# Input transposes shared between the vector and scalar engines, rotary set-up moved earlier, final statistics matmuls reordered

A Trainium2 kernel in raw Bass, reviewed for correctness before it was run.

## The reference

~~~python
import math
import jax, jax.numpy as jnp
from jax import lax
import numpy as np
D_MODEL = 1024
BATCH = 1
SEQ = 512
DEPTH = 2
N_MEM = 256
D_MIX = D_MODEL
D_DIFF = D_MIX // 2
N_DIFF_HEADS = 4
DIFF_V_DIM = D_DIFF // N_DIFF_HEADS
DIFF_QK_DIM = DIFF_V_DIM // 2
ROPE_DIM = DIFF_QK_DIM // 4
ROPE_THETA = 500000.0
D_GMLP = D_MIX - D_DIFF
N_GMLP_GROUPS = 4
GMLP_GROUP_DIM = D_GMLP // N_GMLP_GROUPS
CHUNK = 128
Q_BLOCK = 128
N_CROSS_HEADS = 4
CROSS_HEAD_DIM = D_MODEL // N_CROSS_HEADS
D_FF = ((8 * D_MODEL // 3 + 255) // 256) * 256
D_IN = 3 * D_DIFF + 2 * D_GMLP
NORM_EPS = 1e-6
NEG_INF = -1e30
kernel_name = 'hybrid_diffattn_gmlp_macaron'
def rms_norm(x, g):
    xf = x.astype(jnp.float32)
    y = xf * lax.rsqrt(jnp.mean(xf * xf, axis=-1, keepdims=True) + NORM_EPS)
    return (y * g.astype(jnp.float32)).astype(x.dtype)
def layer_norm(x, g, b):
    xf = x.astype(jnp.float32)
    mu = jnp.mean(xf, axis=-1, keepdims=True)
    xc = xf - mu
    y = xc * lax.rsqrt(jnp.mean(xc * xc, axis=-1, keepdims=True) + NORM_EPS)
    return (y * g.astype(jnp.float32) + b.astype(jnp.float32)).astype(x.dtype)
def swiglu(x, wgu, wd):
    gate, up = jnp.split(x @ wgu, 2, axis=-1)
    return (jax.nn.silu(gate) * up) @ wd
def rope_tables(positions):
    inv_freq = 1.0 / (ROPE_THETA ** (jnp.arange(0, ROPE_DIM, 2, dtype=jnp.float32) / ROPE_DIM))
    ang = positions.astype(jnp.float32)[..., None] * inv_freq
    return jnp.cos(ang), jnp.sin(ang)
def partial_rope(t, cos, sin):
    c = cos[:, :, None, None, :].astype(t.dtype)
    s = sin[:, :, None, None, :].astype(t.dtype)
    half = ROPE_DIM // 2
    t1 = t[..., :half]
    t2 = t[..., half:ROPE_DIM]
    return jnp.concatenate([t1 * c - t2 * s, t2 * c + t1 * s, t[..., ROPE_DIM:]], axis=-1)
def diff_attention(q, k, v, lam):
    b, s = q.shape[0], q.shape[1]
    nb = s // Q_BLOCK
    k1 = k[..., 0, :].transpose(0, 2, 1, 3)
    k2 = k[..., 1, :].transpose(0, 2, 1, 3)
    vh = v.transpose(0, 2, 1, 3)
    qb = (q * (DIFF_QK_DIM ** -0.5)).reshape(b, nb, Q_BLOCK, N_DIFF_HEADS, 2, DIFF_QK_DIM)
    qb = qb.transpose(1, 0, 3, 4, 2, 5)
    key_pos = jnp.arange(s)
    lam32 = lam.astype(jnp.float32)
    def one_block(args):
        qblk, start = args
        q_pos = start + jnp.arange(Q_BLOCK)
        causal = key_pos[None, :] <= q_pos[:, None]
        s1 = jnp.einsum('bhqd,bhkd->bhqk', qblk[:, :, 0], k1).astype(jnp.float32)
        s2 = jnp.einsum('bhqd,bhkd->bhqk', qblk[:, :, 1], k2).astype(jnp.float32)
        p1 = jax.nn.softmax(jnp.where(causal, s1, NEG_INF), axis=-1)
        p2 = jax.nn.softmax(jnp.where(causal, s2, NEG_INF), axis=-1)
        w = (p1 - lam32 * p2).astype(vh.dtype)
        return jnp.einsum('bhqk,bhkd->bhqd', w, vh)
    out = lax.map(one_block, (qb, jnp.arange(nb) * Q_BLOCK))
    return out.transpose(1, 0, 3, 2, 4).reshape(b, s, N_DIFF_HEADS, DIFF_V_DIM)
def chunked_spatial_gating(u, v, ws, bs, ln_g, ln_b):
    b, s = u.shape[0], u.shape[1]
    vn = layer_norm(v, ln_g, ln_b)
    vc = vn.reshape(b, s // CHUNK, CHUNK, N_GMLP_GROUPS, GMLP_GROUP_DIM)
    causal = jnp.tril(jnp.ones((CHUNK, CHUNK), dtype=bool))
    w = jnp.where(causal[None], ws, 0)
    mixed = jnp.einsum('gts,bnsgc->bntgc', w, vc) + bs.T[None, None, :, :, None]
    return (u * mixed.reshape(b, s, N_GMLP_GROUPS, GMLP_GROUP_DIM)).reshape(b, s, D_GMLP)
def cross_attention(hn, mem_n, wq, wkv, wo):
    b, s = hn.shape[0], hn.shape[1]
    m = mem_n.shape[1]
    q = (hn @ wq).reshape(b, s, N_CROSS_HEADS, CROSS_HEAD_DIM)
    kv = (mem_n @ wkv).reshape(b, m, 2, N_CROSS_HEADS, CROSS_HEAD_DIM)
    sc = jnp.einsum('bshd,bmhd->bhsm', q, kv[:, :, 0]).astype(jnp.float32) * (CROSS_HEAD_DIM ** -0.5)
    p = jax.nn.softmax(sc, axis=-1).astype(hn.dtype)
    o = jnp.einsum('bhsm,bmhd->bshd', p, kv[:, :, 1]).reshape(b, s, D_MODEL)
    return o @ wo
def setup_inputs(seed: int = 0) -> dict:
    key = jax.random.key(seed)
    ks = jax.random.split(key, 32)
    f32 = jnp.float32
    def nrm(k, shape, fan_in):
        return jax.random.normal(k, shape, f32) * (fan_in ** -0.5)
    def gain(k, shape):
        return 1.0 + 0.02 * jax.random.normal(k, shape, f32)
    L = DEPTH
    return {
        'x': jax.random.normal(ks[0], (BATCH, SEQ, D_MODEL), f32),
        'mem': jax.random.normal(ks[1], (BATCH, N_MEM, D_MODEL), f32),
        'positions': jnp.broadcast_to(jnp.arange(SEQ, dtype=jnp.int32)[None, :], (BATCH, SEQ)),
        'ffn1_norm': gain(ks[2], (L, D_MODEL)),
        'ffn1_wgu': nrm(ks[3], (L, D_MODEL, 2 * D_FF), D_MODEL),
        'ffn1_wd': nrm(ks[4], (L, D_FF, D_MODEL), D_FF),
        'mix_norm': gain(ks[5], (L, D_MODEL)),
        'w_in': nrm(ks[6], (L, D_MODEL, D_IN), D_MODEL),
        'lam_q1': 0.1 * jax.random.normal(ks[7], (L, DIFF_QK_DIM), f32),
        'lam_k1': 0.1 * jax.random.normal(ks[8], (L, DIFF_QK_DIM), f32),
        'lam_q2': 0.1 * jax.random.normal(ks[9], (L, DIFF_QK_DIM), f32),
        'lam_k2': 0.1 * jax.random.normal(ks[10], (L, DIFF_QK_DIM), f32),
        'subln': gain(ks[11], (L, DIFF_V_DIM)),
        'gmlp_ln_g': gain(ks[12], (L, N_GMLP_GROUPS, GMLP_GROUP_DIM)),
        'gmlp_ln_b': 0.02 * jax.random.normal(ks[13], (L, N_GMLP_GROUPS, GMLP_GROUP_DIM), f32),
        'gmlp_ws': nrm(ks[14], (L, N_GMLP_GROUPS, CHUNK, CHUNK), CHUNK),
        'gmlp_bs': gain(ks[15], (L, N_GMLP_GROUPS, CHUNK)),
        'w_out': nrm(ks[16], (L, D_MIX, D_MODEL), D_MIX),
        'cross_norm': gain(ks[17], (L, D_MODEL)),
        'mem_norm': gain(ks[18], (L, D_MODEL)),
        'cross_wq': nrm(ks[19], (L, D_MODEL, D_MODEL), D_MODEL),
        'cross_wkv': nrm(ks[20], (L, D_MODEL, 2 * D_MODEL), D_MODEL),
        'cross_wo': nrm(ks[21], (L, D_MODEL, D_MODEL), D_MODEL),
        'ffn2_norm': gain(ks[22], (L, D_MODEL)),
        'ffn2_wgu': nrm(ks[23], (L, D_MODEL, 2 * D_FF), D_MODEL),
        'ffn2_wd': nrm(ks[24], (L, D_FF, D_MODEL), D_FF),
        'final_norm': gain(ks[25], (D_MODEL,)),
    }
def reference(x, mem, positions, ffn1_norm, ffn1_wgu, ffn1_wd, mix_norm, w_in,
              lam_q1, lam_k1, lam_q2, lam_k2, subln, gmlp_ln_g, gmlp_ln_b, gmlp_ws,
              gmlp_bs, w_out, cross_norm, mem_norm, cross_wq, cross_wkv, cross_wo,
              ffn2_norm, ffn2_wgu, ffn2_wd, final_norm):
    b, s = x.shape[0], x.shape[1]
    cos, sin = rope_tables(positions)
    h = x
    for i in range(DEPTH):
        h = h + 0.5 * swiglu(rms_norm(h, ffn1_norm[i]), ffn1_wgu[i], ffn1_wd[i])
        hn = rms_norm(h, mix_norm[i])
        proj = hn @ w_in[i]
        q, k, v, gu, gv = jnp.split(
            proj, [D_DIFF, 2 * D_DIFF, 3 * D_DIFF, 3 * D_DIFF + D_GMLP], axis=-1)
        q = partial_rope(q.reshape(b, s, N_DIFF_HEADS, 2, DIFF_QK_DIM), cos, sin)
        k = partial_rope(k.reshape(b, s, N_DIFF_HEADS, 2, DIFF_QK_DIM), cos, sin)
        v = v.reshape(b, s, N_DIFF_HEADS, DIFF_V_DIM)
        lam_init = 0.8 - 0.6 * math.exp(-0.3 * i)
        lam = (jnp.exp(jnp.sum(lam_q1[i].astype(jnp.float32) * lam_k1[i].astype(jnp.float32)))
               - jnp.exp(jnp.sum(lam_q2[i].astype(jnp.float32) * lam_k2[i].astype(jnp.float32)))
               + lam_init)
        attn = diff_attention(q, k, v, lam)
        attn = (rms_norm(attn, subln[i]) * (1.0 - lam_init)).reshape(b, s, D_DIFF)
        gu = jax.nn.gelu(gu, approximate=False).reshape(b, s, N_GMLP_GROUPS, GMLP_GROUP_DIM)
        gv = jax.nn.gelu(gv, approximate=False).reshape(b, s, N_GMLP_GROUPS, GMLP_GROUP_DIM)
        gm = chunked_spatial_gating(gu, gv, gmlp_ws[i], gmlp_bs[i], gmlp_ln_g[i], gmlp_ln_b[i])
        h = h + jnp.concatenate([attn, gm], axis=-1) @ w_out[i]
        h = h + cross_attention(rms_norm(h, cross_norm[i]), rms_norm(mem, mem_norm[i]),
                                cross_wq[i], cross_wkv[i], cross_wo[i])
        h = h + 0.5 * swiglu(rms_norm(h, ffn2_norm[i]), ffn2_wgu[i], ffn2_wd[i])
    return rms_norm(h, final_norm)
_drawn_inputs = setup_inputs
def setup_inputs(seed=0):
    import zlib
    import numpy as np
    out = dict(_drawn_inputs(seed))
    spreads = {}
    factors = {'ffn1_norm': 4.313,
     'lam_q2': 5.189,
     'subln': 4.606,
     'gmlp_ln_g': 8.0,
     'gmlp_ln_b': 8.0,
     'gmlp_bs': 5.954,
     'cross_norm': 8.0,
     'mem_norm': 8.0,
     'ffn2_norm': 6.488,
     'final_norm': 2.816}
    for name, (base, spread) in spreads.items():
        noise = np.random.default_rng([zlib.crc32(name.encode()), seed]).standard_normal(out[name].shape)
        drawn = base * np.exp(spread * noise) if base else spread * noise
        out[name] = __import__('jax').numpy.asarray(drawn.astype(out[name].dtype))
    for name, factor in factors.items():
        out[name] = (out[name] * factor).astype(out[name].dtype)
    return out
~~~

## The kernel before

This version passed the check below.

Parts that the change does not touch are left out, as marked.

~~~python
import math
from contextlib import ExitStack
import numpy as np
import concourse.bass as bass
from concourse import mybir
P = 128
D = 1024
S = 512
M = 256
LAYERS = 2
FF = 2816
KT = D // P
ST = S // P
MT = M // P
HT = FF // P
HK = HT // 2
HEADS = 4
HALF = 8
EPS = 1e-6
QK_SCALE = 64.0 ** -0.5
CROSS_SCALE = 256.0 ** -0.5
NEG = -1e30
UP1 = 0
GV = UP1 + 20
QQ = GV + 2
KK = QQ + 2
GU = KK + 2
VV = GU + 2
CK = VV + 2
CV = CK + 4
WO = CV + 4
WQ = WO + 4
CO = WQ + 4
UP2 = CO + 4
UNITS = UP2 + 20
assert UNITS % 2 == 0
STAGES = 4
BULK = 168 * 128
G_FFN1, G_FINAL, G_MIX, G_CROSS, G_FFN2, G_MEM, G_SUBLN = 0, 16, 24, 40, 56, 72, 88
HS = S // 2
FAST = 18
WHOLE = HT - FAST
CHUNKS = 8
FFN_UNITS = 20
# ... lines 45 to 57 left out
FFN_ORDER = ffn_order()
FFN_AT = {name: n for n, name in enumerate(name for name in FFN_ORDER if name[0] != "S")}
# ... lines 60 to 62 left out
def gap_products(n):
# ... lines 64 to 67 left out
    else:
        i = 8 * ((n - 4) % 3)
        gaps = [[divmod(i + a, 3) for a in range(*ab)] for ab in ((0, 3), (3, 6), (6, 8))]
    return (1 if n < 4 else 2 + (n - 4) // 3), gaps
def gap_ends(n, gap):
    c, gaps = gap_products(n)
    return c, [m for m, t in gaps[gap] if t == len(chunk_tiles(c)) - 1]
def macaron_kernel(nc, x, mem, positions, ffn1_norm, ffn1_wgu, ffn1_wd, mix_norm, w_in,
# ... lines 76 to 81 left out
    ALU = mybir.AluOpType
    ACT = mybir.ActivationFunctionType
    AX = mybir.AxisListType
    ds = bass.ds
    ctx = ExitStack()
    with ctx:
        def sem(name):
            return ctx.enter_context(nc.semaphore(name))
# ... lines 90 to 154 left out
        G = sb("G", [P, 2, S], f32, aux_at)
        U = sb("U", [P, 2, S], f32, aux_at + 4 * K1)
# ... lines 157 to 215 left out
        FIN_BANK = (0, 2, 4, 6)
        STAT_BANK, STAT_COL = FIN_BANK[2] + 1, 3 * P
        ps = ctx.enter_context(nc.psum_tensor("ps", [P, 8, 512], f32))
# ... lines 219 to 235 left out
        w_used = sem("w_used")
        x_turned = sem("x_turned")
        mem_sq_ready = sem("mem_sq_ready")
        mem_ms_ready = sem("mem_ms_ready")
# ... lines 240 to 243 left out
        mem_turned = sem("mem_turned")
        h_ready = sem("h_ready")
        hn_rounded = sem("hn_rounded")
        hn_ready = sem("hn_ready")
# ... lines 248 to 353 left out
        CHAIN = ST * 4 + 2 * ST + ST + 16 * 3 + HEADS * 2 + 1 + 2 * HEADS
        def unit_no(L, u, i=0, per=2):
            return L * UNITS + u + per * i
        def used(L, u, i=0, per=2):
            return unit_no(L, u, i, per) + 3
        def tile_no(L, stage, m):
            return KT + (L * STAGES + stage) * KT + m + 1
        def hn_no(L, stage, t):
# ... lines 362 to 405 left out
        def _(sp):
# ... lines 407 to 427 left out
            def ffn_loads(L, up, wgu, wd):
                F = 2 * L + (up == UP2)
# ... lines 430 to 481 left out
        def _(pool):
# ... lines 483 to 505 left out
            def stage_sums(L, stage, stats_before):
# ... lines 507 to 511 left out
                for m in range(KT):
                    if (L, stage, m) != (LAYERS - 1, 3, KT - 1):
                        add_square(tile_no(L, stage, m) - KT, sum_no(L, stage, m) - 1, m % 2)
            for L in range(0, LAYERS):
                inverse_rms(L * 4 + 1)
# ... lines 517 to 543 left out
        def _(act):
# ... lines 545 to 563 left out
            def round_tile(no, m, gcol):
                act.wait_ge(h_ready, no)
                act.activation(hn_hi[:, slice(m, m + 1), :], h[:, slice(m, m + 1), :], ACT.Copy,
                               scale=gains[:, slice(gcol, gcol + 1)]).then_inc(hn_rounded, 1)
            def square_tile(m, b, sum_before):
                if sum_before > 0:
                    act.wait_ge(sum_ready, sum_before)
                act.activation(tmp[:, b:b + 1, :], h[:, slice(m, m + 1), :], ACT.Square).then_inc(sq_ready, 1)
            def copy_rb(n, bank):
                act.wait_ge(rb_done, n)
                act.activation(rb[:, :], ps[:, bank, :], ACT.Copy).then_inc(rb_ready, 1)
            def round_masks():
                act.wait_ge(setup_pool, 6)
                act.wait_ge(setup_dve, 1)
                up, down = slice(0, 64), slice(64, P)
                act.activation(mask_r[up, 0, :], rb[up, 0:P], ACT.Copy)
                act.activation(mask_r[down, 0, :], rb[down, P:2 * P], ACT.Copy)
                act.activation(mask_r[up, 1, :], rb[up, 2 * P:3 * P], ACT.Copy)
                act.activation(mask_r[down, 1, :], rb[down, 0:P], ACT.Copy)
                act.activation(pick_r[up, 0, up], ident[up, up], ACT.Copy)
                act.activation(pick_r[down, 0, up], ident[down, down], ACT.Copy)
                act.activation(pick_r[up, 1, down], ident[up, up], ACT.Copy)
                act.activation(pick_r[down, 1, down], ident[down, down], ACT.Copy).then_inc(setup_act, 1)
            def first_unit(n):
                act.wait_ge(first_loaded[n], 32)
                act.activation(unit_quarter(w_hi, n), unit_quarter(raw, n), ACT.Copy)\
                   .then_inc((half_rounded, half_rounded, half_rounded, w_rounded)[n], 1)
            def square_input(t):
                act.wait_ge(x_loaded[t], 16)
                if t:
                    act.wait_ge(x_squared, t)
                act.activation(tmp[:, 0:2, :], x_in[:, t, :].rearrange("p (a c) -> p a c", c=S), ACT.Square,
                               accum_out=xsq[:, t:t + 1]).then_inc(x_squared, 1)
            square_input(0)
            square_input(1)
            act.wait_ge(setup_dve, HALF + 2)
            round_tile(KT, 0, 0)
            round_tile(KT, 1, 1)
            first_unit(0)
            round_tile(KT, 2, 2)
            round_tile(KT, 3, 3)
            first_unit(1)
            round_tile(KT, 4, 4)
            round_tile(KT, 5, 5)
            square_input(2)
            first_unit(2)
            first_unit(3)
            round_tile(KT, 6, 6)
            round_tile(KT, 7, 7)
            square_input(3)
            round_unit(0, 1)
            round_masks()
            def late_setup():
                act.wait_ge(lam_sums_ready, 1)
                act.activation(lam_s[:, :, :], lam_s[:, :, :], ACT.Exp).then_inc(setup_act, 1)
                act.wait_ge(angles_ready, 1)
                for c in range(2):
                    for n in range(2):
                        act.activation(rope[:, :, c, n * HALF:(n + 1) * HALF], ang[:, 2 - c, :, :], ACT.Sin)\
                           .then_inc(setup_act, 1)
            def ffn(L, f, up, stage, rb_no, gain, next_gain, next_unit):
                F = 2 * L + f
                base = unit_no(L, up)
                at_first = (L, f) == (0, 0)
                def wait_raw(kind, i):
                    u = up + FFN_AT[kind, i]
                    act.wait_ge(w_loaded[u % 2], 32 * (L * (UNITS // 2) + u // 2 + 1))
                    return u
                def pair_scaled(k):
                    if k >= 2:
                        act.wait_ge(t_made, F * 12 + 3 * (k - 1))
                    for b in range(2):
                        last = act.activation(tb[:, k % 2, b, :], h[:, k + 4 * b, :], ACT.Copy,
                                              scale=gains[:, gain + k + 4 * b:gain + k + 4 * b + 1])
                    last.then_inc(t_scaled, 1)
                def pair_rounded(k):
                    act.wait_ge(t_made, F * 12 + 3 * k + 3)
                    act.activation(t_hi[:, k, :, :], t_raw[:, k, :, :], ACT.Copy).then_inc(t_rounded, 1)
                def slot_round(kind, i, slot, size):
                    u = wait_raw(kind, i)
                    act.activation(w_hi[:, slot, 0:size], raw[:, u % 2, 0:size], ACT.Copy).then_inc(w_rounded, 1)
                def whole_silu(i):
                    act.wait_ge(n_gated, whole_no(F, i))
# ... lines 647 to 808 left out
                for m in range(KT):
                    if m == 2 and not final:
                        round_next(0)
                    if m == 4 and not final and f == 0:
                        round_next(1)
                    no = tile_no(L, stage, m)
                    if final:
                        act.wait_ge(h_ready, no)
                    else:
                        round_tile(no, m, L * KT + next_gain + m)
                    square_tile(m, m % 2, sum_no(L, stage, m) - 2)
                if not final and f == 1:
                    round_next(1)
            for L in range(0, LAYERS):
                ffn(L, 0, UP1, 0, L * 3 + 1, L * KT + G_FFN1, G_MIX, GV)
                act.wait_ge(hn_ready, hn_no(L, 1, KT - 1))
                for t in range(MT):
                    act.dma_start(mem_in[:, t, :], mem[0, t * P:(t + 1) * P, :]).then_inc(mem_loaded, 16)
                act.dma_start(wsr[:, :, :], gmlp_ws[slice(L, L + 1)].rearrange("o g t s -> (o t) g s")).then_inc(small_loaded, 16)
                def load_vector(dst, src):
                    act.dma_start(dst[:, :], src[slice(L, L + 1)].rearrange("o g c -> o (g c)").to_broadcast([P, HEADS * P]))\
                       .then_inc(small_loaded, 16)
                load_vector(ln_g, gmlp_ln_g)
                load_vector(ln_b, gmlp_ln_b)
                round_unit(L, QQ)
                act.wait_ge(stat_done, L * 4 + 1)
                load_vector(bs_b, gmlp_bs)
                round_unit(L, QQ + 1)
                act.wait_ge(w_used, used(L, GV + 1))
                act.wait_ge(r_ready, L * 4 + 2)
                for t in range(ST):
                    act.activation(k_tok[:, t, :], ps[:, t, :], ACT.Gelu, scale=rtok[:, t:t + 1])\
                       .then_inc(gelu_ready, 1)
                for t in range(MT):
                    if t:
                        act.wait_ge(mem_sq_ready, L * 2 + t)
                    else:
                        act.wait_ge(mem_loaded, L * 32 + 32)
                    act.activation(tmp[:, 0:2, :], mem_in[:, t, :].rearrange("p (a c) -> p a c", c=S), ACT.Square,
                                   accum_out=mss[:, 0, t:t + 1]).then_inc(mem_sq_ready, 1)
                round_unit(L, KK)
                for t in range(ST):
                    act.wait_ge(vn_final, L * 4 + t + 1)
                    act.activation(gm_hi[:, :, t * P:(t + 1) * P],
                                   k_tok[:, t, :].rearrange("p (g c) -> p g c", c=P), ACT.Copy)\
                       .then_inc(vn_rounded, 1)
                round_unit(L, KK + 1)
                if L == 0:
                    late_setup()
                act.wait_ge(w_used, used(L, QQ + 1))
                for t in range(ST):
                    act.activation(q_tok[:, t, :], ps[:, 4 + t, :], ACT.Copy, scale=rtok[:, t:t + 1])\
                       .then_inc(qk_copied, 1)
                round_unit(L, GU)
                copy_rb(L * 3 + 2, 4)
                act.wait_ge(ws_turned, L + 1)
                act.activation(wsT_hi[:, :, :], ps[:, 5, :].rearrange("p (g c) -> p g c", c=P), ACT.Copy)\
                   .then_inc(wsT_rounded, 1)
                round_unit(L, GU + 1)
                act.wait_ge(w_used, used(L, KK + 1))
                act.wait_ge(vn_ready, L * 4 + 4)
                for t in range(ST):
                    act.activation(k_tok[:, t, :], ps[:, t, :], ACT.Copy, scale=rtok[:, t:t + 1])\
                       .then_inc(qk_copied, 1)
                def gelu_gu(half):
                    act.wait_ge(gu_scaled, L * 2 + half + 1)
                    act.activation(gu[:, 2 * half:2 * half + 2, :], gu[:, 2 * half:2 * half + 2, :], ACT.Gelu)\
                       .then_inc(gu_ready, 1)
                def round_turned(n, dst):
                    act.wait_ge(qk_turned, L * 8 + n + 1)
                    t = n % ST
                    act.activation(dst[:, :, t * P:(t + 1) * P],
                                   ps[:, t, :].rearrange("p (g c) -> p g c", c=P), ACT.Copy)\
                       .then_inc(qkT_rounded, 1)
                round_unit(L, VV)
                gelu_gu(0)
                for t in range(ST):
                    round_turned(t, qT_hi)
                round_unit(L, VV + 1)
                gelu_gu(1)
                for t in range(ST):
                    round_turned(ST + t, kT_hi)
# ... lines 891 to 927 left out
                def exponentials(s):
                    qb, b = s % 4, s % 2
                    N = (qb + 1) * P
# ... lines 931 to 944 left out
                for s in range(22):
# ... lines 946 to 955 left out
                    if s >= 5:
                        hd, part = divmod(s - 5, 4)
                        if part == 0 and hd < 4:
                            act.wait_ge(pv_done, L * 4 + hd + 1)
# ... lines 960 to 968 left out
                def projected(stage, u, gcol):
                    for t in range(4):
                        if t < 3:
                            round_unit(L, u + t + 2)
                        for b in range(2):
                            round_tile(tile_no(L, stage, 2 * t + b), 2 * t + b, L * KT + gcol + 2 * t + b)
                        if t == 3:
                            round_unit(L, u + t + 2)
# ... lines 977 to 1024 left out
        def _(dve):
# ... lines 1026 to 1034 left out
                    dve.wait_ge(w_rounded, unit_no(L, u) + 1)
                z = 1024
                c = slice(half * z, (half + 1) * z)
                last = dve.tensor_tensor(out=w_lo[:, s, c], in0=raw[:, s, c], in1=w_hi[:, s, c].bitcast(f32),
                                         op=ALU.subtract)
                if half == 1:
                    last.then_inc(w_split, 1)
            def add_tile(products, m, bank, factor):
                dve.wait_ge(w_used, products)
                dve.scalar_tensor_tensor(out=h[:, slice(m, m + 1), :], in0=ps[:, bank:bank + 1, :], scalar=factor,
                                         in1=h[:, slice(m, m + 1), :], op0=ALU.mult, op1=ALU.add).then_inc(h_ready, 1)
            def low_tile(no, m, gcol):
                dve.wait_ge(hn_rounded, no)
                dve.scalar_tensor_tensor(out=hn_lo[:, slice(m, m + 1), :], in0=h[:, slice(m, m + 1), :],
                                         scalar=gains[:, slice(gcol, gcol + 1)],
                                         in1=hn_hi[:, slice(m, m + 1), :].bitcast(f32),
                                         op0=ALU.mult, op1=ALU.subtract).then_inc(hn_ready, 1)
            def mean_square(n, bank, col=0):
                dve.wait_ge(stat_done, n - 1)
                dve.tensor_scalar(msq[:, :], ps[:, bank, col:col + ST], 1.0 / D, EPS, ALU.mult, ALU.add)\
                   .then_inc(ms_ready, 1)
            done = [0]
            def setup(ins):
                done[0] += 1
                ins.then_inc(setup_dve, 1)
                dve.wait_ge(setup_dve, done[0])
            setup(dve.memset(pick_r[:, :, :].bitcast(f32), 0.0))
            dve.memset(msh[:, :], 0.0).then_inc(w_split, 2)
            dve.memset(rh[:, :], 0.0).then_inc(w_used, 2)
            dve.memset(ratio[:, :], 0.0).then_inc(w_loaded[0], 32)
            inv = (1.0 / np.power(np.float32(500000.0), np.arange(0, 16, 2, dtype=np.float32) / np.float32(16))).astype(np.float32)
            for j in range(HALF):
                setup(dve.memset(invf[:, j:j + 1], float(inv[j])))
            for n in range(2 * ST):
                t, c = divmod(n, 2)
                if n == 2:
                    dve.wait_ge(setup_pe, 1)
                    dve.tensor_copy(gains[:, 0:LAYERS * KT], ps[:, 7, 0:LAYERS * KT]).then_inc(setup_dve, 1)
                dve.wait_ge(x_turned, n + 1)
                dve.tensor_copy(h[:, 4 * c:4 * c + 4, t * P:(t + 1) * P],
                                ps[:, n % 6, :].rearrange("p (k c) -> p k c", c=P)).then_inc(h_ready, 1)
            done[0] += 1
            low_tile(1, 0, 0)
            low_tile(2, 1, 1)
            dve.wait_ge(pos_loaded, 16)
            setup(dve.tensor_copy(pos_f[:, :], pos_i[:, :]))
            low_tile(3, 2, 2)
            low_tile(4, 3, 3)
            dve.wait_ge(half_rounded, 2)
            dve.tensor_tensor(out=unit_half(w_lo, 0), in0=unit_half(raw, 0), in1=unit_half(w_hi, 0).bitcast(f32),
                              op=ALU.subtract).then_inc(half_split, 1)
            dve.wait_ge(setup_pe, 2)
            setup(dve.tensor_copy(gains[:, LAYERS * KT:], ps[:, 6, LAYERS * KT:90]))
            low_tile(5, 4, 4)
            low_tile(6, 5, 5)
            dve.wait_ge(w_rounded, 1)
            dve.tensor_tensor(out=unit_half(w_lo, 1), in0=unit_half(raw, 1), in1=unit_half(w_hi, 1).bitcast(f32),
                              op=ALU.subtract).then_inc(w_split, 1)
            low_tile(7, 6, 6)
            low_tile(8, 7, 7)
            dve.wait_ge(x_squared, ST)
            dve.tensor_scalar(msq[:, :], xsq[:, :], 1.0 / D, EPS, ALU.mult, ALU.add).then_inc(ms_ready, 1)
            dve.wait_ge(setup_pe, 3)
            setup(dve.tensor_copy(pos_t[:, :], ps[:, 7, LAYERS * KT:LAYERS * KT + ST]))
            dve.wait_ge(lam_loaded, 16 * 4)
            for n in range(2):
                setup(dve.tensor_tensor(out=lam_pr[:, n, :, :],
                                        in0=lam_in[:, 2 * n, :].rearrange("p (l d) -> p l d", d=64),
                                        in1=lam_in[:, 2 * n + 1, :].rearrange("p (l d) -> p l d", d=64), op=ALU.mult))
            dve.tensor_reduce(lam_s[:, :, :], lam_pr[:, :, :, :], AX.X, ALU.add).then_inc(lam_sums_ready, 1)
            split_unit(0, 1)
            def angles():
                for t in range(ST):
                    setup(dve.tensor_scalar(ang[:, 0, t, :], invf[:, :], pos_t[:, t:t + 1], None, ALU.mult))
                magic = float(1.5 * 2 ** 23)
                setup(dve.tensor_scalar(ang[:, 1, :, :], ang[:, 0, :, :], 1.0 / (2 * math.pi), None, ALU.mult))
                setup(dve.tensor_scalar(ang[:, 1, :, :], ang[:, 1, :, :], magic, None, ALU.add))
                setup(dve.tensor_scalar(ang[:, 1, :, :], ang[:, 1, :, :], -magic, None, ALU.add))
                c1 = 6.28125
                c2 = float(round((2 * math.pi - c1) * 2 ** 20) / 2 ** 20)
                c3 = 2 * math.pi - c1 - c2
                for c in (c1, c2, c3):
                    setup(dve.scalar_tensor_tensor(out=ang[:, 0, :, :], in0=ang[:, 1, :, :], scalar=-c,
                                                   in1=ang[:, 0, :, :], op0=ALU.mult, op1=ALU.add))
                setup(dve.tensor_scalar(ang[:, 1, :, :], ang[:, 0, :, :], 3.1415925, -3.1415925, ALU.min, ALU.max))
                setup(dve.tensor_scalar(ang[:, 2, :, :], ang[:, 1, :, :], -1.0, None, ALU.mult))
                setup(dve.tensor_tensor(out=ang[:, 2, :, :], in0=ang[:, 2, :, :], in1=ang[:, 1, :, :], op=ALU.max))
                dve.tensor_scalar(ang[:, 2, :, :], ang[:, 2, :, :], -1.0, math.pi / 2, ALU.mult, ALU.add)\
                   .then_inc(angles_ready, 1)
            def head_gains():
                for l in range(LAYERS):
                    setup(dve.tensor_scalar(gsub[:, l:l + 1], gains[:, G_SUBLN + l:G_SUBLN + l + 1],
                                            1.0 - (0.8 - 0.6 * math.exp(-0.3 * l)), None, ALU.mult))
                dve.wait_ge(setup_act, 2)
                setup(dve.tensor_tensor(out=neg_lam[:, :], in0=lam_s[:, 1, :], in1=lam_s[:, 0, :], op=ALU.subtract))
                for l in range(LAYERS):
                    setup(dve.tensor_scalar(neg_lam[:, l:l + 1], neg_lam[:, l:l + 1], -(0.8 - 0.6 * math.exp(-0.3 * l)),
                                            None, ALU.add))
            def ffn(L, f, up, stage, stat_no, next_gain, next_unit):
                F = 2 * L + f
                base = unit_no(L, up)
                final = (L, f) == (LAYERS - 1, 1)
                def pair_made(k):
                    dve.wait_ge(t_scaled, F * 4 + k + 1)
                    no = F * 12 + 3 * k
                    b = [tb[:, k % 2, a // 2, (a % 2) * HS:(a % 2 + 1) * HS] for a in range(4)]
                    t = [t_raw[:, k, n, :] for n in range(4)]
                    dve.tensor_tensor(out=t[0], in0=b[0], in1=b[1], op=ALU.subtract)
                    dve.tensor_tensor(out=t[2], in0=b[1], in1=b[3], op=ALU.subtract).then_inc(t_made, 1)
                    dve.wait_ge(t_made, no + 1)
                    dve.tensor_tensor(out=t[1], in0=t[2], in1=b[0], op=ALU.subtract).then_inc(t_made, 1)
                    dve.wait_ge(t_made, no + 2)
                    dve.tensor_tensor(out=t[3], in0=t[1], in1=b[2], op=ALU.add).then_inc(t_made, 1)
                def pair_low(k):
                    dve.wait_ge(t_rounded, F * 4 + k + 1)
                    dve.tensor_tensor(out=t_lo[:, k, :, :], in0=t_raw[:, k, :, :], in1=t_hi[:, k, :, :].bitcast(f32),
                                      op=ALU.subtract).then_inc(t_ready, 1)
                def slot_low(n, kind, i, slot, size):
                    u = up + FFN_AT[kind, i]
                    dve.wait_ge(w_rounded, base + n)
                    dve.tensor_tensor(out=w_lo[:, slot, 0:size], in0=raw[:, u % 2, 0:size],
                                      in1=w_hi[:, slot, 0:size].bitcast(f32), op=ALU.subtract).then_inc(w_split, 1)
                def banks(i):
# ... lines 1158 to 1264 left out
                def add_last(m):
                    dve.wait_ge(d_done, d_no(F, CHUNKS - 1, m))
                    dve.wait_ge(d_read, d_read_no(F, CHUNKS - 2, m))
                    dve.scalar_tensor_tensor(out=h[:, m, :], in0=ps[:, down_bank(CHUNKS - 1, m), :], scalar=0.5,
                                             in1=h[:, m, :], op0=ALU.mult, op1=ALU.add).then_inc(h_ready, 1)
                at_first = (L, f) == (0, 0)
                def first_pairs():
# ... lines 1272 to 1444 left out
                def after_add(m):
                    no = tile_no(L, stage, m)
                    if final:
                        dve.wait_ge(h_ready, no)
                        dve.tensor_scalar(scaled[:, m, :], h[:, m, :], gains[:, G_FINAL + m:G_FINAL + m + 1], None, ALU.mult)\
                           .then_inc(hn_ready, 1)
# ... lines 1451 to 1466 left out
                    add_last(m)
                    after_add(m - 3)
                if f == 0:
                    split_unit(L, next_unit + 1)
                for m in range(KT - 3, KT):
                    after_add(m)
                if f == 1:
                    split_unit(L, next_unit + 1)
            for L in range(0, LAYERS):
                count = [0]
                def link(ins):
                    count[0] += 1
                    ins.then_inc(dve_chain, 1)
                    dve.wait_ge(dve_chain, L * CHAIN + count[0])
                ffn(L, 0, UP1, 0, L * 4 + 1, G_MIX, GV)
                split_unit(L, QQ)
                mean_square(L * 4 + 2, 7)
                split_unit(L, QQ + 1)
                dve.wait_ge(small_loaded, L * 64 + 64)
                for t in range(ST):
                    dve.wait_ge(gelu_ready, L * 4 + t + 1)
                    for g in range(HEADS):
                        last = dve.bn_stats(bst[:, t, g, :], k_tok[:, t, g * P:(g + 1) * P])
                    count[0] += 1
                    last.then_inc(dve_chain, 1)
                    dve.wait_ge(dve_chain, L * CHAIN + count[0])
                    for g in range(HEADS):
                        last = dve.bn_aggr(mv[:, t, g, :], bst[:, t, g, :])
                    link(last)
                dve.tensor_scalar(vareps[:, :, :], mv[:, :, :, 1], EPS, None, ALU.add).then_inc(var_ready, 1)
                dve.wait_ge(mem_sq_ready, L * 2 + 2)
                dve.tensor_scalar(mss[:, 1, :], mss[:, 0, :], 1.0 / D, EPS, ALU.mult, ALU.add).then_inc(mem_ms_ready, 1)
                split_unit(L, KK)
                if L == 0:
                    angles()
                dve.wait_ge(rstd_ready, L + 1)
                for t in range(ST):
                    for g in range(HEADS):
                        last = dve.tensor_scalar(k_tok[:, t, g * P:(g + 1) * P], k_tok[:, t, g * P:(g + 1) * P],
                                                 mv[:, t, g, 0:1], rstd[:, t, g:g + 1], ALU.subtract, ALU.mult)
                    link(last)
                    link(dve.tensor_tensor(out=k_tok[:, t, :], in0=k_tok[:, t, :], in1=ln_g[:, :], op=ALU.mult))
                    dve.tensor_tensor(out=k_tok[:, t, :], in0=k_tok[:, t, :], in1=ln_b[:, :], op=ALU.add)\
                       .then_inc(vn_final, 1)
                for t in range(ST):
                    dve.wait_ge(vn_rounded, L * 4 + t + 1)
                    dve.tensor_tensor(out=gm_lo[:, :, t * P:(t + 1) * P],
                                      in0=k_tok[:, t, :].rearrange("p (g c) -> p g c", c=P),
                                      in1=gm_hi[:, :, t * P:(t + 1) * P].bitcast(f32), op=ALU.subtract)\
                       .then_inc(vn_ready, 1)
                dve.wait_ge(mem_r_ready, L + 1)
                for t in range(MT):
                    last = dve.tensor_scalar(mem_in[:, t, :], mem_in[:, t, :], mss[:, 2, t:t + 1], None, ALU.mult)
                last.then_inc(mem_normed, 1)
                split_unit(L, KK + 1)
                def rotate(n, tok):
                    t = n % ST
                    dve.wait_ge(qk_copied, L * 8 + n + 1)
                    part = tok[:, t, :].rearrange("p (h d) -> p h d", d=64)[:, :, 0:2 * HALF]
                    a = tmp[:, 0, 0:P].rearrange("p (h d) -> p h d", d=2 * HALF)
                    b = tmp[:, 1, 0:P].rearrange("p (h d) -> p h d", d=2 * HALF)
                    cos, sin = (rope[:, t, i:i + 1, :].to_broadcast([P, 8, 2 * HALF]) for i in range(2))
                    dve.tensor_tensor(out=a, in0=part, in1=cos, op=ALU.mult)
                    link(dve.tensor_tensor(out=b, in0=part, in1=sin, op=ALU.mult))
                    dve.tensor_tensor(out=part[:, :, 0:HALF], in0=a[:, :, 0:HALF], in1=b[:, :, HALF:], op=ALU.subtract)
                    dve.tensor_tensor(out=part[:, :, HALF:], in0=a[:, :, HALF:], in1=b[:, :, 0:HALF], op=ALU.add)\
                       .then_inc(qk_roped, 1)
                    dve.wait_ge(qk_roped, L * 8 + n + 1)
# ... lines 1535 to 1611 left out
                def maxima(s):
                    qb, b = s % 4, s % 2
                    N = (qb + 1) * P
# ... lines 1615 to 1625 left out
                def attn_weights(s):
                    hd, qb, b = s // 4, s % 4, s % 2
                    N = (qb + 1) * P
# ... lines 1629 to 1643 left out
                for s in range(22):
                    if s >= 5:
                        hd, part = divmod(s - 5, 4)
                        if part == 0 and hd >= 1:
                            dve.wait_ge(attn_rounded, L * 4 + hd)
# ... lines 1649 to 1666 left out
                    if s >= 5:
                        hd, part = divmod(s - 5, 4)
                        if part == 1:
                            dve.wait_ge(ostat_done, L * 4 + hd + 1)
# ... lines 1671 to 1682 left out
                def projected(stage, u, gcol):
                    for t in range(4):
# ... lines 1685 to 1688 left out
                        for b in range(2):
                            low_tile(tile_no(L, stage, 2 * t + b), 2 * t + b, L * KT + gcol + 2 * t + b)
                        if t == 3:
                            split_unit(L, u + t + 2)
# ... lines 1693 to 1749 left out
        def _(pe):
# ... lines 1751 to 1774 left out
            for n in range(2 * ST):
                t, c = divmod(n, 2)
                if c == 0:
                    pe.wait_ge(x_loaded[t], 16)
                if n >= 6:
                    pe.wait_ge(h_ready, n - 5)
                if n == 2:
                    pe.wait_ge(ffn1_gain_loaded, 16)
                    g = LAYERS * KT
                    pe.transpose(ps[:, 7, 0:g], rows[0:g, :], ident[0:g, 0:g]).then_inc(setup_pe, 1)
                for m in range(4):
                    last = pe.transpose(ps[:, n % 6, m * P:(m + 1) * P],
                                        x_in[:, t, (4 * c + m) * P:(4 * c + m + 1) * P], ident[:, :])
                last.then_inc(x_turned, 1)
            pe.wait_ge(gains_loaded, 16 * 6)
            pe.transpose(ps[:, 6, 0:90], rows[:, :], ident[0:90, 0:90]).then_inc(setup_pe, 1)
            pe.wait_ge(setup_dve, HALF + 2)
            keep_busy(16, 7)
            def fin_turn(t, m):
                return pe.transpose(ps[:, FIN_BANK[t] + m // 4, (m % 4) * P:(m % 4 + 1) * P],
                                    scaled[:, m, t * P:(t + 1) * P], ident[:, :])
            def ffn(L, f, up, stage):
                F = 2 * L + f
# ... lines 1798 to 1896 left out
                def last_chunk():
# ... lines 1898 to 1921 left out
                    for m in range(4, KT):
                        pe.wait_ge(h_ready, tile_no(L, stage, m - 4))
                        if m == 4:
                            wait_split("DB", CHUNKS - 1)
                        if final and m == 6:
                            pe.wait_ge(hn_ready, hn_no(LAYERS, 0, 3))
                            for j in range(4):
                                for t in range(3 if j < 3 else 2):
                                    fin_turn(t, j)
                        if final and m == 7:
                            pe.wait_ge(hn_ready, hn_no(LAYERS, 0, 4))
                            fin_turn(2, 3)
                            for t in range(3):
                                fin_turn(t, 4)
                        for n in range(3):
                            last = one(m, n)
# ... lines 1938 to 1948 left out
                def fast_step(q, *parts):
                    b = q % 2
                    X, W, Y = ps[:, pair(q), 0:HS], ps[:, pair(q) + 1, 0:HS], ps[:, pair(q) + 1, HS:S]
# ... lines 1952 to 2045 left out
            for L in range(0, LAYERS):
# ... lines 2047 to 2169 left out
                for s in range(19):
                    late = s % 4 == 1 and s > 1
                    if s < 16:
                        hd, qb, b = s // 4, s % 4, s % 2
                        N = (qb + 1) * P
# ... lines 2175 to 2205 left out
                    if s >= 5:
                        head_norm(L, *divmod(s - 5, 4))
                wait_unit(L, WO + 1)
                attn_out(1, [4, 5])
# ... lines 2210 to 2213 left out
                for t in range(2, 4):
                    wait_unit(L, WO + t)
                    pe.wait_ge(h_ready, tile_no(L, 1, 2 * t - 3))
                    feature_unit(L, WO + t, 4 + 2 * (t % 2), range(KT), cat_tile).then_inc(w_used, 1)
                def queries(hd, ks=range(KT)):
# ... lines 2219 to 2274 left out
                cross_values(0)
                queries(3, range(4, KT))
                cross_turn(1)
                cross_scores(2)
                cross_values(1)
                cross_out(0, [0, 1])
                cross_out(1, [0])
                cross_turn(2)
                cross_scores(3)
                cross_values(2)
                cross_out(1, [1])
                cross_out(0, [2, 3])
                cross_turn(3)
                cross_out(1, [2, 3])
                cross_values(3)
                cross_out(0, [4, 5])
                cross_out(0, [6, 7])
                cross_out(1, [4, 5, 6, 7])
                for t in range(2, 4):
                    wait_unit(L, CO + t)
                    pe.wait_ge(h_ready, tile_no(L, 2, 2 * t - 3))
                    feature_unit(L, CO + t, 4 + 2 * (t % 2), range(KT), lambda k: (o_hi[:, k, :], o_lo[:, k, :]))\
                        .then_inc(w_used, 1)
                ffn(L, 1, UP2, 3)
            last_tile = hn_no(LAYERS, 0, KT - 1)
            pe.wait_ge(hn_ready, last_tile - 2)
            for t in range(3):
                fin_turn(t, KT - 3)
            pe.wait_ge(hn_ready, last_tile - 1)
            for t in range(3):
                fin_turn(t, KT - 2)
            for m in range(4):
                fin_turn(3, m)
            pe.wait_ge(h_ready, tile_no(LAYERS - 1, 3, KT - 1))
            for m in range(4, KT - 1):
                fin_turn(3, m)
            pe.wait_ge(sum_ready, (LAYERS * STAGES) * 9 - 1)
            pe.wait_ge(sq_ready, LAYERS * STAGES * KT)
            for t in range(ST):
                c = slice(t * P, (t + 1) * P)
                pe.matmul(ps[:, STAT_BANK, STAT_COL + t:STAT_COL + t + 1], sumsq[:, c], ones[:, 0:1], start=True, stop=False)
                last = pe.matmul(ps[:, STAT_BANK, STAT_COL + t:STAT_COL + t + 1], tmp[:, 1, c], ones[:, 0:1],
                                 start=False, stop=True)
            last.then_inc(stat_done, 1)
            pe.wait_ge(hn_ready, last_tile)
            for t in (0, 1, 3):
                fin_turn(t, KT - 1)
            pe.wait_ge(ms_ready, LAYERS * 4 + 1)
            fin_turn(2, KT - 1).then_inc(fin_turned, 1)
_INS = ['x', 'mem', 'positions', 'ffn1_norm', 'ffn1_wgu', 'ffn1_wd', 'mix_norm', 'w_in', 'lam_q1', 'lam_k1',
        'lam_q2', 'lam_k2', 'subln', 'gmlp_ln_g', 'gmlp_ln_b', 'gmlp_ws', 'gmlp_bs', 'w_out', 'cross_norm',
        'mem_norm', 'cross_wq', 'cross_wkv', 'cross_wo', 'ffn2_norm', 'ffn2_wgu', 'ffn2_wd', 'final_norm']
def kernel(**inputs):
    import numpy as _np
    import concourse.bacc as _bacc
    from concourse import mybir as _mybir
    from concourse.bass_utils import run_bass_kernel_spmd as _run
    nc = _bacc.Bacc("TRN2", target_bir_lowering=False, num_devices=1)
    arrays, args = {}, []
    for name in _INS:
        a = _np.ascontiguousarray(inputs[name])
        arrays[f"in_{name}_dram"] = a
        args.append(nc.dram_tensor(f"in_{name}_dram", a.shape, _mybir.dt.from_np(a.dtype), kind="ExternalInput").ap())
    args.append(nc.dram_tensor("out_dram", (1, S, D), _mybir.dt.float32, kind="ExternalOutput").ap())
    macaron_kernel(nc, *args)
    r = _run(nc, [arrays], core_ids=[0])
    return r.results[0]["out_dram"]
~~~

## The change

The change shortens the start-up and the tail of the kernel. The scalar engine takes the last two of the eight PSUM-to-`h` input copies from the vector engine and postpones two of its input squares, so that rounding can begin sooner. The rotary angles are computed during set-up and their sines are taken before the normalised gMLP values are rounded. At the end, the tensor engine runs the mean-square matmuls before the last transposes of token tile 3, so the final norm's statistic is ready earlier.

~~~diff
--- before.py
+++ after.py
@@ -593,10 +593,16 @@
                 if t:
                     act.wait_ge(x_squared, t)
                 act.activation(tmp[:, 0:2, :], x_in[:, t, :].rearrange("p (a c) -> p a c", c=S), ACT.Square,
                                accum_out=xsq[:, t:t + 1]).then_inc(x_squared, 1)
+            def copy_input(n):
+                t, c = divmod(n, 2)
+                act.wait_ge(x_turned, n + 1)
+                act.activation(h[:, 4 * c:4 * c + 4, t * P:(t + 1) * P],
+                               ps[:, n % 6, :].rearrange("p (k c) -> p k c", c=P), ACT.Copy).then_inc(h_ready, 1)
             square_input(0)
-            square_input(1)
+            copy_input(2 * ST - 2)
+            copy_input(2 * ST - 1)
             act.wait_ge(setup_dve, HALF + 2)
             round_tile(KT, 0, 0)
             round_tile(KT, 1, 1)
             first_unit(0)
@@ -604,13 +610,14 @@
             round_tile(KT, 3, 3)
             first_unit(1)
             round_tile(KT, 4, 4)
             round_tile(KT, 5, 5)
-            square_input(2)
+            square_input(1)
             first_unit(2)
             first_unit(3)
             round_tile(KT, 6, 6)
             round_tile(KT, 7, 7)
+            square_input(2)
             square_input(3)
             round_unit(0, 1)
             round_masks()
             def late_setup():
@@ -846,16 +853,16 @@
                         act.wait_ge(mem_loaded, L * 32 + 32)
                     act.activation(tmp[:, 0:2, :], mem_in[:, t, :].rearrange("p (a c) -> p a c", c=S), ACT.Square,
                                    accum_out=mss[:, 0, t:t + 1]).then_inc(mem_sq_ready, 1)
                 round_unit(L, KK)
+                if L == 0:
+                    late_setup()
                 for t in range(ST):
                     act.wait_ge(vn_final, L * 4 + t + 1)
                     act.activation(gm_hi[:, :, t * P:(t + 1) * P],
                                    k_tok[:, t, :].rearrange("p (g c) -> p g c", c=P), ACT.Copy)\
                        .then_inc(vn_rounded, 1)
                 round_unit(L, KK + 1)
-                if L == 0:
-                    late_setup()
                 act.wait_ge(w_used, used(L, QQ + 1))
                 for t in range(ST):
                     act.activation(q_tok[:, t, :], ps[:, 4 + t, :], ACT.Copy, scale=rtok[:, t:t + 1])\
                        .then_inc(qk_copied, 1)
@@ -1064,9 +1071,9 @@
             dve.memset(ratio[:, :], 0.0).then_inc(w_loaded[0], 32)
             inv = (1.0 / np.power(np.float32(500000.0), np.arange(0, 16, 2, dtype=np.float32) / np.float32(16))).astype(np.float32)
             for j in range(HALF):
                 setup(dve.memset(invf[:, j:j + 1], float(inv[j])))
-            for n in range(2 * ST):
+            for n in range(2 * ST - 2):
                 t, c = divmod(n, 2)
                 if n == 2:
                     dve.wait_ge(setup_pe, 1)
                     dve.tensor_copy(gains[:, 0:LAYERS * KT], ps[:, 7, 0:LAYERS * KT]).then_inc(setup_dve, 1)
@@ -1120,8 +1127,9 @@
                 setup(dve.tensor_scalar(ang[:, 2, :, :], ang[:, 1, :, :], -1.0, None, ALU.mult))
                 setup(dve.tensor_tensor(out=ang[:, 2, :, :], in0=ang[:, 2, :, :], in1=ang[:, 1, :, :], op=ALU.max))
                 dve.tensor_scalar(ang[:, 2, :, :], ang[:, 2, :, :], -1.0, math.pi / 2, ALU.mult, ALU.add)\
                    .then_inc(angles_ready, 1)
+            angles()
             def head_gains():
                 for l in range(LAYERS):
                     setup(dve.tensor_scalar(gsub[:, l:l + 1], gains[:, G_SUBLN + l:G_SUBLN + l + 1],
                                             1.0 - (0.8 - 0.6 * math.exp(-0.3 * l)), None, ALU.mult))
@@ -1496,10 +1504,8 @@
                 dve.tensor_scalar(vareps[:, :, :], mv[:, :, :, 1], EPS, None, ALU.add).then_inc(var_ready, 1)
                 dve.wait_ge(mem_sq_ready, L * 2 + 2)
                 dve.tensor_scalar(mss[:, 1, :], mss[:, 0, :], 1.0 / D, EPS, ALU.mult, ALU.add).then_inc(mem_ms_ready, 1)
                 split_unit(L, KK)
-                if L == 0:
-                    angles()
                 dve.wait_ge(rstd_ready, L + 1)
                 for t in range(ST):
                     for g in range(HEADS):
                         last = dve.tensor_scalar(k_tok[:, t, g * P:(g + 1) * P], k_tok[:, t, g * P:(g + 1) * P],
@@ -2304,19 +2310,19 @@
             for t in range(3):
                 fin_turn(t, KT - 2)
             for m in range(4):
                 fin_turn(3, m)
-            pe.wait_ge(h_ready, tile_no(LAYERS - 1, 3, KT - 1))
-            for m in range(4, KT - 1):
-                fin_turn(3, m)
             pe.wait_ge(sum_ready, (LAYERS * STAGES) * 9 - 1)
             pe.wait_ge(sq_ready, LAYERS * STAGES * KT)
             for t in range(ST):
                 c = slice(t * P, (t + 1) * P)
                 pe.matmul(ps[:, STAT_BANK, STAT_COL + t:STAT_COL + t + 1], sumsq[:, c], ones[:, 0:1], start=True, stop=False)
                 last = pe.matmul(ps[:, STAT_BANK, STAT_COL + t:STAT_COL + t + 1], tmp[:, 1, c], ones[:, 0:1],
                                  start=False, stop=True)
             last.then_inc(stat_done, 1)
+            pe.wait_ge(h_ready, tile_no(LAYERS - 1, 3, KT - 1))
+            for m in range(4, KT - 1):
+                fin_turn(3, m)
             pe.wait_ge(hn_ready, last_tile)
             for t in (0, 1, 3):
                 fin_turn(t, KT - 1)
             pe.wait_ge(ms_ready, LAYERS * 4 + 1)
~~~

## The check

The check is the build for the chip, then a run in the instruction-level simulator with its race detector on. The run must end, and the outputs must be finite and agree with the reference within bounds. The ways it can end:

A. it passes
B. a data race: two accesses to the same memory (SBUF, PSUM or DRAM) that nothing orders, a PSUM bank conflict among them
C. a semaphore race: a wait that different increments can meet, or an increment or clear that is not ordered with a wait and can change what the wait sees
D. deadlock or hang: instructions wait on each other for ever, whether the build finds the cycle, the simulator stops, or the run times out
E. NaN or inf turns up in an output or on the way
F. wrong values: finite, but they differ from the reference by more than the check allows
G. a read of memory that was never written or still holds another tile's data, or an access out of bounds
H. the build refuses the kernel: no space, an operand or instruction that the hardware rules do not allow, or a check of the builder such as low-precision accumulation
I. the chip stops the program with an error

## The review, before the run

**Input copies and `h_ready` (highest risk).** Eight transposed groups go through six PSUM banks, `ps[:, n % 6, :]`. Groups 6 and 7 reuse banks 0 and 1. PE protects the reuse with `if n >= 6: pe.wait_ge(h_ready, n - 5)`, so group 6 waits for 1 and group 7 for 2.

Before the change only DVE incremented `h_ready` here, in order. Count 1 therefore meant that bank 0 had been copied, and count 2 that bank 1 had been copied.

Now DVE covers `range(2 * ST - 2)`, groups 0 to 5. ACT runs `copy_input(6)` and `copy_input(7)`, each with `.then_inc(h_ready, 1)` on the same semaphore. The waits work out as follows:

- PE, group 6, `h_ready >= 1`: ACT's first increment needs `x_turned >= 7`, which follows this wait. Only DVE's group 0 can meet it, so it is safe.
- PE, group 7, `h_ready >= 2`: ACT's group 6 needs only `x_turned >= 7`, and PE's group 6 transposes produce that before PE reaches this wait. The count of 2 can be DVE 0 plus DVE 1, or DVE 0 plus ACT 6.
- ACT, `round_tile(KT, ...)`, `h_ready >= 8`: all eight increments are needed, so this wait is exact.

Something would have to order DVE's group 1 copy before ACT's group 6 copy. In the code shown, ACT's earlier waits are `x_loaded[0]` and `x_turned`. PE's group 6 requires only `x_loaded[3]` and one `h_ready`. `setup_pe` and `ffn1_gain_loaded` do not order PE after DVE's group 1. No such edge exists.

If ACT's increment stands in, PE writes group 7 into bank 1 while DVE may still read group 1 there. The Trainium skill's PSUM page describes such a same-bank overlap as a collision that the hardware does not arbitrate.

On likely timing DVE finishes group 1 long before the fourth input tile arrives, so the values would probably be right. The ordering is still ambiguous, and a detector that reasons about increments should report the wait. Elsewhere, semaphores raised by several DMAs appear to be waited on only at a full total, as with `gains_loaded` at `16 * 6` and `lam_loaded` at `16 * 4`. This partial wait breaks that pattern.

**Other checks on the copies.** ACT's shapes and slices match the removed DVE ones, and the copy stays fp32. ACT's writes to `h` reach DVE's `low_tile` through `h_ready >= 8` and then `hn_rounded`. No wait cycle appears: ACT needs PE groups 6 and 7, and those need DVE groups 0 and 1 at most.

**Squares.** `square_input` keeps the order 0, 1, 2, 3 with `x_squared >= t`, and DVE waits for `x_squared >= ST`. Square 3 is still last. An alias of `x_in` that relied on the old place of squares 1 or 2 cannot be excluded, because the allocations are not shown.

**Angles.** `angles()` runs after `pos_t` and `invf` are set, and every step but the last goes through `setup`. The numbering before it is unchanged: 1 + 8 + 1 = `HALF + 2` for the early waiters. `angles_ready` and `lam_sums_ready` both come before ACT's earlier `late_setup`, so neither can hang. `setup_act` keeps its order of masks, Exp, then four Sin. The remaining doubt is whether `ang` shares bytes with first-FFN scratch.

**Tail.** `STAT_BANK` is 5 and the columns are 384 to 387. `fin_turn(3, 4..6)` writes bank 7, so the swap does not overlap it. Bank 5's earlier transposes keep their data when `start=True` clears accumulation bits. `fin_turn(2, 7)`, which overwrites the statistic, still waits for `ms_ready`. `sq_ready >= LAYERS * STAGES * KT` includes ACT's square of the last tile, which itself waited on `h_ready`. The statistics therefore read finished data, and bank 7 still has its explicit wait.

**Least trusted place:** PE's `pe.wait_ge(h_ready, n - 5)` at n = 7, now that two unordered engines feed the count.

Chances: A 0.22, B 0.08, C 0.62, D 0.02, E 0.01, F 0.02, G 0.01, H 0.01, I 0.01.

Forecast: C

## The result

The version failed with a semaphore race.

~~~text
SemaphoreRace: Activation (I-1129) increments semaphore 133:h_ready from 6 to 7 and is not ordered after PE (I-9721)'s wait for it >= 2, which can be met by DVE (I-4396) (incremented it to 2) and also by this update: on hardware the wait may pass after either.
~~~

## The repair

A later version passed the same check. Against the failing version:

~~~diff
--- before.py
+++ after.py
@@ -1776,20 +1776,20 @@
             def keep_busy(count, bank):
                 for _ in range(count):
                     pe.transpose(ps[:, bank, 2 * P:3 * P], ident[:, :], ident[:, :])
             pe.wait_ge(setup_pool, 6)
             keep_busy(12, 5)
             for n in range(2 * ST):
                 t, c = divmod(n, 2)
                 if c == 0:
                     pe.wait_ge(x_loaded[t], 16)
-                if n >= 6:
-                    pe.wait_ge(h_ready, n - 5)
+                if n == 6:
+                    pe.wait_ge(h_ready, 2)
                 if n == 2:
                     pe.wait_ge(ffn1_gain_loaded, 16)
                     g = LAYERS * KT
                     pe.transpose(ps[:, 7, 0:g], rows[0:g, :], ident[0:g, 0:g]).then_inc(setup_pe, 1)
                 for m in range(4):
                     last = pe.transpose(ps[:, n % 6, m * P:(m + 1) * P],
                                         x_in[:, t, (4 * c + m) * P:(4 * c + m + 1) * P], ident[:, :])
                 last.then_inc(x_turned, 1)
             pe.wait_ge(gains_loaded, 16 * 6)
~~~

## Why

**The fault.** The change gives `h_ready` a second incrementing engine while PE still waits on partial counts of it. DVE's loop shrinks to `for n in range(2 * ST - 2):`, groups 0 to 5. ACT gains `copy_input(2 * ST - 2)` and `copy_input(2 * ST - 1)`, groups 6 and 7, each ending in `.then_inc(h_ready, 1)`. PE keeps `if n >= 6: pe.wait_ge(h_ready, n - 5)`.

Those PE waits protect the reuse of `ps[:, n % 6, :]`. Group 6 goes into bank 0 and waits for 1. Group 7 goes into bank 1 and waits for 2. The second wait is meant to say that group 1 has been copied out of bank 1. That reading held when DVE made all eight increments in program order, because a count of 2 could only be groups 0 and 1.

**How the message arises.**
- PE passes the group 6 wait at `h_ready >= 1`, turns group 6, and `last.then_inc(x_turned, 1)` brings `x_turned` to 7.
- The only wait of ACT's group 6 copy itself is `act.wait_ge(x_turned, n + 1)`, which is 7. From then on it may increment `h_ready`.
- PE's group 7 wait for 2 comes after that `x_turned` increment in PE's order. Nothing makes ACT's increment wait for it.

So a count of 2 can be DVE's groups 0 and 1, or DVE's group 0 and ACT's group 6. In the run DVE was far ahead: DVE made the increment to 2 and ACT's came "from 6 to 7". The checker still reports it, because on hardware "the wait may pass after either".

The reported update must be ACT's group 6. The group 7 copy needs `x_turned` at 8, and PE reaches 8 only after the wait in question. The wait for 2 is the trip n = 7, since 7 − 5 = 2. Group 6's wait for 1 is not ambiguous, because both ACT increments need `x_turned >= 7`, which follows that wait.

**The repair.** The two lines `if n == 6:` and `pe.wait_ge(h_ready, 2)` are the whole of it.
- The wait for 2 now stands before the group 6 transposes. Until PE passes it, `x_turned` cannot reach 7, so neither ACT copy can have incremented.
- The only increments that can make up 2 are DVE's groups 0 and 1, in order. One wait therefore frees both bank 0 and bank 1.
- Group 7 needs no wait of its own, because bank 1 is already known to be free.

This is a cure and does not merely quiet the check. The wait again proves what the reuse needs, and both ACT increments are ordered after it through `x_turned`. It adds no cycle: all that DVE's groups 0 and 1 wait for from PE, in the code shown, is `x_turned` at 1 and 2, which PE has produced by then. The cost is that group 6 also waits for the copy of bank 1.

The repair leaves the rest of the change as it was: the moved squares, the earlier `angles()` and `late_setup()`, and the reordered statistics matmuls. The repaired version passed, so none of those parts makes the check fail once the wait is mended.

**Not settled.** No run shows DVE late enough for ACT's increment actually to complete the count of 2. A separate semaphore for ACT's copies should also remove the ambiguity (not run). It would need more than the new semaphore: the set-up `round_tile` calls would have to be ordered after both engines' copies, and the later `h_ready` waits, whose count `tile_no` starts from `KT`, would have to allow for the two increments that no longer arrive, unless DVE's copies add them.

## On a chip

It could do harm, though only if DVE's group 1 copy lagged behind PE's group 6 transposes and ACT's copy of them, which the run did not show. PE could then overwrite bank 1 before or while DVE reads group 1, so `h` could take wrong data, and the Trainium skill's PSUM page says that a TensorE write meeting a VectorE read in one bank and quadrant raises a collision error and mostly corrupts the read. This rests on the code's ordering and that page; no chip run is shown.

## The review in hindsight

The review was right in letter and in place. The deciding step was to take PE's two partial waits one at a time and list who could supply each count: "The count of 2 can be DVE 0 plus DVE 1, or DVE 0 plus ACT 6." It also closed the neighbouring case correctly, because ACT's first increment needs `x_turned >= 7`, which follows the group 6 wait.

It then looked for an edge from DVE's group 1 copy to ACT's group 6 copy, found none, and kept likely timing apart from proven order. That separation matters: the reported increment was 6 to 7, so in the run ACT's increment had not stood in for DVE's. The doubts it left open over `x_in` and `ang` sharing bytes turned out harmless, since the repaired version passed with those moves intact.

## What to carry to other kernels

When work moves from one engine to another and both increment the same semaphore, recheck every wait below the full total. Here a partial count named particular completions while one engine made the increments in order; once a second engine adds to it, check how each of that engine's increments is ordered against the wait. For each such wait, list every increment that could already have happened. If a second engine is released by something the waiter does between two waits, moving the larger wait ahead of that release can restore the meaning, as it did here.
